# Attention: one ScalarE copy evacuates both transposed-probability banks; SwiGLU: the last block's hidden transposes move ahead of the previous block's second down panel

A Trainium2 kernel in raw Bass, reviewed for correctness before it was run.

## The reference

~~~python
import jax, jax.numpy as jnp
from jax import lax
import numpy as np
D_MODEL = 1024
BATCH = 1
SEQ = 256
DEPTH = 2
N_MIXERS = 2
N_HEADS = 16
N_KV_HEADS = 4
HEAD_DIM = D_MODEL // N_HEADS
GROUP = N_HEADS // N_KV_HEADS
QKV_DIM = (N_HEADS + 2 * N_KV_HEADS) * HEAD_DIM
WINDOW = 128
BLOCK = 128
ROPE_THETA = 10000.0
CONV_WIDTH = 31
CONV_HALF = CONV_WIDTH // 2
D_FF = 3584
N_EXPERTS = 8
TOP_K = 2
LN_EPS = 1e-5
N_EVEN = (DEPTH + 1) // 2
N_ODD = DEPTH // 2
DN_ALPHA = (2 * DEPTH) ** 0.25
DN_BETA = (8 * DEPTH) ** -0.25
NEG_INF = -1e30
kernel_name = 'hybrid_swa_conformer_moe_deepnorm'
def layer_norm(x, g, b):
    xf = x.astype(jnp.float32)
    mu = jnp.mean(xf, axis=-1, keepdims=True)
    var = jnp.mean(jnp.square(xf - mu), axis=-1, keepdims=True)
    y = (xf - mu) * lax.rsqrt(var + LN_EPS) * g.astype(jnp.float32) + b.astype(jnp.float32)
    return y.astype(x.dtype)
def rope(t, cos, sin):
    tf = t.astype(jnp.float32)
    t1, t2 = jnp.split(tf, 2, axis=-1)
    rot = jnp.concatenate([-t2, t1], axis=-1)
    return (tf * cos[None, :, None, :] + rot * sin[None, :, None, :]).astype(t.dtype)
def windowed_gqa(x, w_qkv, sink, w_o):
    B, S, _ = x.shape
    nb = S // BLOCK
    qkv = x @ w_qkv
    q, k, v = jnp.split(qkv, [N_HEADS * HEAD_DIM, (N_HEADS + N_KV_HEADS) * HEAD_DIM], axis=-1)
    q = q.reshape(B, S, N_HEADS, HEAD_DIM)
    k = k.reshape(B, S, N_KV_HEADS, HEAD_DIM)
    v = v.reshape(B, S, N_KV_HEADS, HEAD_DIM)
    pos = jnp.arange(S, dtype=jnp.float32)
    inv_freq = ROPE_THETA ** (-jnp.arange(0, HEAD_DIM, 2, dtype=jnp.float32) / HEAD_DIM)
    ang = pos[:, None] * inv_freq[None, :]
    ang = jnp.concatenate([ang, ang], axis=-1)
    cos, sin = jnp.cos(ang), jnp.sin(ang)
    q = rope(q, cos, sin).reshape(B, nb, BLOCK, N_KV_HEADS, GROUP, HEAD_DIM)
    k = rope(k, cos, sin)
    def band(t):
        tp = jnp.pad(t, ((0, 0), (BLOCK, BLOCK), (0, 0), (0, 0)))
        tp = tp.reshape(B, nb + 2, BLOCK, N_KV_HEADS, HEAD_DIM)
        return jnp.concatenate([tp[:, :-2], tp[:, 1:-1], tp[:, 2:]], axis=2)
    kb, vb = band(k), band(v)
    s = jnp.einsum('bnqkgd,bnjkd->bnkgqj', q, kb).astype(jnp.float32) * (HEAD_DIM ** -0.5)
    blk = jnp.arange(nb)[:, None, None] * BLOCK
    qpos = blk + jnp.arange(BLOCK)[None, :, None]
    kpos = blk - BLOCK + jnp.arange(3 * BLOCK)[None, None, :]
    valid = (jnp.abs(kpos - qpos) <= WINDOW) & (kpos >= 0) & (kpos < S)
    s = jnp.where(valid[None, :, None, None], s, NEG_INF)
    sk = sink.astype(jnp.float32).reshape(N_KV_HEADS, GROUP)[None, None, :, :, None, None]
    m = jnp.maximum(jnp.max(s, axis=-1, keepdims=True), sk)
    p = jnp.exp(s - m)
    p = p / (jnp.sum(p, axis=-1, keepdims=True) + jnp.exp(sk - m))
    o = jnp.einsum('bnkgqj,bnjkd->bnqkgd', p.astype(vb.dtype), vb)
    return o.reshape(B, S, N_HEADS * HEAD_DIM) @ w_o
def conformer_conv(x, pw1_w, pw1_b, dw_w, dw_b, norm_g, norm_b, pw2_w, pw2_b):
    h = x @ pw1_w + pw1_b
    a, g = jnp.split(h, 2, axis=-1)
    h = a * jax.nn.sigmoid(g)
    h = lax.conv_general_dilated(
        h, dw_w[:, None, :].astype(h.dtype), window_strides=(1,),
        padding=[(CONV_HALF, CONV_HALF)],
        dimension_numbers=('NWC', 'WIO', 'NWC'),
        feature_group_count=D_MODEL) + dw_b
    h = jax.nn.silu(layer_norm(h, norm_g, norm_b))
    return h @ pw2_w + pw2_b
def swiglu(x, w_gate, w_up, w_down):
    return (jax.nn.silu(x @ w_gate) * (x @ w_up)) @ w_down
def moe_swiglu(x, router, w_gate, w_up, w_down):
    B, S, D = x.shape
    xt = x.reshape(B * S, D)
    logits = (xt @ router).astype(jnp.float32)
    top_v, top_i = lax.top_k(logits, TOP_K)
    gates = jax.nn.softmax(top_v, axis=-1)
    combine = jnp.sum(jax.nn.one_hot(top_i, N_EXPERTS, dtype=jnp.float32) * gates[..., None], axis=1)
    y = jnp.zeros((B * S, D), jnp.float32)
    for e in range(N_EXPERTS):
        y = y + combine[:, e:e + 1] * swiglu(xt, w_gate[e], w_up[e], w_down[e]).astype(jnp.float32)
    return y.astype(x.dtype).reshape(B, S, D)
def setup_inputs(seed: int = 0) -> dict:
    key = jax.random.key(seed)
    ks = jax.random.split(key, 24)
    f32 = jnp.float32
    def nrm(k, shape, scale):
        return jax.random.normal(k, shape, f32) * scale
    d_in = D_MODEL ** -0.5
    w_qk = nrm(ks[1], (N_EVEN, D_MODEL, (N_HEADS + N_KV_HEADS) * HEAD_DIM), d_in)
    w_v = nrm(ks[2], (N_EVEN, D_MODEL, N_KV_HEADS * HEAD_DIM), d_in * DN_BETA)
    return {
        'x': jax.random.normal(ks[0], (BATCH, SEQ, D_MODEL), f32),
        'attn_w_qkv': jnp.concatenate([w_qk, w_v], axis=-1),
        'attn_sink': nrm(ks[3], (N_EVEN, N_HEADS), 0.5),
        'attn_w_o': nrm(ks[4], (N_EVEN, N_HEADS * HEAD_DIM, D_MODEL), d_in * DN_BETA),
        'conv_pw1_w': nrm(ks[5], (N_ODD, D_MODEL, 2 * D_MODEL), d_in),
        'conv_pw1_b': nrm(ks[6], (N_ODD, 2 * D_MODEL), 0.02),
        'conv_dw_w': nrm(ks[7], (N_ODD, CONV_WIDTH, D_MODEL), CONV_WIDTH ** -0.5),
        'conv_dw_b': nrm(ks[8], (N_ODD, D_MODEL), 0.02),
        'conv_norm_g': 1.0 + nrm(ks[9], (N_ODD, D_MODEL), 0.02),
        'conv_norm_b': nrm(ks[10], (N_ODD, D_MODEL), 0.02),
        'conv_pw2_w': nrm(ks[11], (N_ODD, D_MODEL, D_MODEL), d_in * DN_BETA),
        'conv_pw2_b': nrm(ks[12], (N_ODD, D_MODEL), 0.02),
        'ffn_w_gate': nrm(ks[13], (N_EVEN, D_MODEL, D_FF), d_in),
        'ffn_w_up': nrm(ks[14], (N_EVEN, D_MODEL, D_FF), d_in),
        'ffn_w_down': nrm(ks[15], (N_EVEN, D_FF, D_MODEL), D_FF ** -0.5 * DN_BETA),
        'moe_router': nrm(ks[16], (N_ODD, D_MODEL, N_EXPERTS), d_in),
        'moe_w_gate': nrm(ks[17], (N_ODD, N_EXPERTS, D_MODEL, D_FF), d_in),
        'moe_w_up': nrm(ks[18], (N_ODD, N_EXPERTS, D_MODEL, D_FF), d_in),
        'moe_w_down': nrm(ks[19], (N_ODD, N_EXPERTS, D_FF, D_MODEL), D_FF ** -0.5 * DN_BETA),
        'ln_mix_g': 1.0 + nrm(ks[20], (DEPTH, D_MODEL), 0.02),
        'ln_mix_b': nrm(ks[21], (DEPTH, D_MODEL), 0.02),
        'ln_ffn_g': 1.0 + nrm(ks[22], (DEPTH, D_MODEL), 0.02),
        'ln_ffn_b': nrm(ks[23], (DEPTH, D_MODEL), 0.02),
    }
def reference(x, attn_w_qkv, attn_sink, attn_w_o, conv_pw1_w, conv_pw1_b, conv_dw_w, conv_dw_b,
              conv_norm_g, conv_norm_b, conv_pw2_w, conv_pw2_b, ffn_w_gate, ffn_w_up, ffn_w_down,
              moe_router, moe_w_gate, moe_w_up, moe_w_down, ln_mix_g, ln_mix_b, ln_ffn_g, ln_ffn_b):
    for i in range(DEPTH):
        j = i // N_MIXERS
        if i % N_MIXERS == 0:
            mix = windowed_gqa(x, attn_w_qkv[j], attn_sink[j], attn_w_o[j])
        else:
            mix = conformer_conv(x, conv_pw1_w[j], conv_pw1_b[j], conv_dw_w[j], conv_dw_b[j],
                                 conv_norm_g[j], conv_norm_b[j], conv_pw2_w[j], conv_pw2_b[j])
        x = layer_norm(DN_ALPHA * x + mix, ln_mix_g[i], ln_mix_b[i])
        if i % 2 == 0:
            ffn = swiglu(x, ffn_w_gate[j], ffn_w_up[j], ffn_w_down[j])
        else:
            ffn = moe_swiglu(x, moe_router[j], moe_w_gate[j], moe_w_up[j], moe_w_down[j])
        x = layer_norm(DN_ALPHA * x + ffn, ln_ffn_g[i], ln_ffn_b[i])
    return x
_drawn_inputs = setup_inputs
def setup_inputs(seed=0):
    import zlib
    import numpy as np
    out = dict(_drawn_inputs(seed))
    spreads = {}
    factors = {'attn_sink': 34.743,
     'conv_pw1_b': 8.0,
     'conv_dw_b': 6.663,
     'conv_norm_g': 8.0,
     'conv_norm_b': 22.55,
     'conv_pw2_b': 2.709}
    for name, (base, spread) in spreads.items():
        noise = np.random.default_rng([zlib.crc32(name.encode()), seed]).standard_normal(out[name].shape)
        drawn = base * np.exp(spread * noise) if base else spread * noise
        out[name] = __import__('jax').numpy.asarray(drawn.astype(out[name].dtype))
    for name, factor in factors.items():
        out[name] = (out[name] * factor).astype(out[name].dtype)
    return out
~~~

## The kernel before

This version passed the check below.

Parts that the change does not touch are left out, as marked.

~~~python
from contextlib import ExitStack
import concourse.bass as bass
from concourse import mybir
import numpy as np
P = 128
D = 1024
T = 256
TT = T // P
KT = D // P
HEADS, KV, HD = 16, 4, 64
PAIRS = HEADS // 2
QT = PAIRS + KV // 2
TAPS, HALF_TAPS = 31, 15
FF = 3584
FB = FF // 512
EXPERTS = 8
BANK = 512
PANEL = 2048
RAW, SPLIT = 7, 3
PER_FFN = 6 * FB
LN_EPS = 1e-5
ALPHA = 4.0 ** 0.25
DVE_EARLY, DVE_LATE, POOL_TILE, PE_TILES = (0, 1, 2), (4,), 3, (5, 6, 7)
TAP_GROUP = 4
EARLY_TAPS = 10
N_QKV = 0
N_WO = N_QKV + 6
N_FFN = N_WO + 4
N_PW1 = N_FFN + PER_FFN
N_PW2 = N_PW1 + 8
N_MOE = N_PW2 + 4
C_ID, C_TRI, C_ONE, C_IOTA = 0, 128, 256, 384
C_MASK = C_IOTA + 256
C_COS = C_MASK + 512
C_SIN = C_COS + TT * 32
C_NSIN = C_SIN + TT * 32
C_END = C_NSIN + TT * 32
def build(nc, x, attn_w_qkv, attn_sink, attn_w_o, conv_pw1_w, conv_pw1_b, conv_dw_w, conv_dw_b,
# ... lines 39 to 43 left out
    ALU, ACT, AX = mybir.AluOpType, mybir.ActivationFunctionType, mybir.AxisListType
    ctx = ExitStack()
    def sb(name, shape, dt=fp32, where=ctx):
        return where.enter_context(nc.sbuf_tensor(name, shape, dt))
    def sem(name):
        return ctx.enter_context(nc.semaphore(name))
    with ctx:
# ... lines 51 to 53 left out
        X = sb("X", [P, TT, D])
# ... lines 55 to 64 left out
        psum = ctx.enter_context(nc.psum_tensor("psum", [P, 8, BANK], fp32))
# ... lines 66 to 76 left out
        probs = sb("probs", [P, 3, 4, T], where=attn)
        pT = sb("pT", [P, 2, 2, TT, T], where=attn)
        row_max = sb("row_max", [P, 3, 4], where=attn)
        neg_max = sb("neg_max", [P, 3, 4], where=attn)
# ... lines 81 to 118 left out
        top_idx_f = sb("top_idx_f", [P, TT, EXPERTS])
        gate_arg = sb("gate_arg", [P, TT])
        gate_exp = sb("gate_exp", [P, TT])
        gates = sb("gates", [P, TT, 2])
        combine = sb("combine", [P, TT, EXPERTS + 1])
        combine2 = sb("combine2", [P, TT, EXPERTS])
        chosen = sb("chosen", [P, TT, EXPERTS])
        chosen2 = sb("chosen2", [P, TT, EXPERTS])
        slot = sb("slot", [P, TT, EXPERTS + 1])
        two_tiles = sb("two_tiles", [1, EXPERTS], i32)
        landed = [sem(f"landed{i}") for i in range(RAW)]
        hi_ready = sem("hi_ready")
        lo_ready = sem("lo_ready")
        panel_used = sem("panel_used")
        x_in = [sem(f"x_in{half}") for half in range(2)]
        ident_in = sem("ident_in")
        consts_in = sem("consts_in")
        sink_in = sem("sink_in")
        gb_in = sem("gb_in")
        conv_in = sem("conv_in")
        router_in = sem("router_in")
        out_done = sem("out_done")
        dve_done = sem("dve_done")
        half_set = sem("half_set")
        x_ready = sem("x_ready")
        half_summed = sem("half_summed")
        var_ready = sem("var_ready")
        rstd_ready = sem("rstd_ready")
        xT_psum, xT_hi_ready, xT_lo_ready = sem("xT_psum"), sem("xT_hi_ready"), sem("xT_lo_ready")
        rope_terms, rope_added, v_ready = sem("rope_terms"), sem("rope_added"), sem("v_ready")
        qkT_psum, qkT_act, qkT_dve = sem("qkT_psum"), sem("qkT_act"), sem("qkT_dve")
        scores, masked, maxed, exped = sem("scores"), sem("masked"), sem("maxed"), sem("exped")
        probs_ready = sem("probs_ready")
        pT_psum, pT_act, pT_dve = sem("pT_psum"), sem("pT_act"), sem("pT_dve")
        o_psum, o_hi, o_lo = sem("o_psum"), sem("o_hi"), sem("o_lo")
        silu_done, h_ready = sem("silu_done"), sem("h_ready")
        hT_psum, hT_hi_ready, hT_lo_ready = sem("hT_psum"), sem("hT_hi_ready"), sem("hT_lo_ready")
        pads_zero, conv_colsT, taps_ready = sem("pads_zero"), sem("conv_colsT"), sem("taps_ready")
        sig_done, glu_done = sem("sig_done"), sem("glu_done")
        diag_ready, diag_used = sem("diag_ready"), sem("diag_used")
        conv_act, conv_dve, conv_pool = sem("conv_act"), sem("conv_dve"), sem("conv_pool")
        conv_late = sem("conv_late")
        pool_term_ready = sem("pool_term_ready")
        mean_psum, centred, squared, cvar_psum = sem("mean_psum"), sem("centred"), sem("squared"), sem("cvar_psum")
        cvar_ready, crstd_ready, scaled = sem("cvar_ready"), sem("crstd_ready"), sem("scaled")
        crstd_diag, crstd_psum = sem("crstd_diag"), sem("crstd_psum")
        act_out, z_hi, z_lo = sem("act_out"), sem("z_hi"), sem("z_lo")
        x_scaled = sem("x_scaled")
        logits_psum, gate_arg_ready, gate_exp_ready = sem("logits_psum"), sem("gate_arg_ready"), sem("gate_exp_ready")
        chosen_ready, slot_psum, routed = sem("chosen_ready"), sem("slot_psum"), sem("routed")
        moe_zero = sem("moe_zero")
        rx_act, rx_dve = sem("rx_act"), sem("rx_dve")
        x_hi_ready, x_lo_ready, pick_ready = sem("x_hi_ready"), sem("x_lo_ready"), sem("pick_ready")
        xg_psum, xg_hi_ready, xg_lo_ready = sem("xg_psum"), sem("xg_hi_ready"), sem("xg_lo_ready")
        ye_hi_ready, ye_lo_ready = sem("ye_hi_ready"), sem("ye_lo_ready")
        pickT_psum, pickT_ready = sem("pickT_psum"), sem("pickT_ready")
        scattered, y_added = sem("scattered"), sem("y_added")
        assert PER_FFN % RAW == 0 and PER_FFN % SPLIT == 0
        dmas_before = [0] * (N_MOE + 1)
        seen = [0] * RAW
        for n in range(N_MOE):
            seen[n % RAW] += 2 if N_WO <= n < N_WO + 4 else 1
            dmas_before[n] = seen[n % RAW]
        def number_of(n0, per, e):
            return n0 if e is None else e * per + n0
        def number(n0, e):
            return number_of(n0, PER_FFN, e)
# ... lines 186 to 195 left out
        def ffn_panels():
            for j in range(FB):
                for kind in ("gate", "up"):
                    for half in range(2):
                        yield kind, j, half
                if j:
                    for half in range(2):
                        yield "down", j - 1, half
            for half in range(2):
                yield "down", FB - 1, half
        FFN_AT = {what: k for k, what in enumerate(ffn_panels())}
        G_B, U_B, Y_B = (0, 1), (2, 3), ((4, 5), (6, 7))
        XT_BANK = (4, 4, 0, 4)
        def gather_bank(turn, i):
            return 2 * i if isinstance(turn, int) else (0, 0, 2, 2)[i]
        def bank(i, a=0, b=BANK):
            return psum[:, i, a:b]
        def heads_view(ap):
            return ap.rearrange("p (h s d) -> p h s d", s=2, d=HD // 2)
# ... lines 215 to 220 left out
        def _(sp):
# ... lines 222 to 226 left out
            def load_ffn(first, e, w_gate, w_up, w_down):
                for k, (kind, j, half) in enumerate(ffn_panels()):
                    if kind == "down":
                        src, dst = tall(w_down, 2 * j + half), raw_as(first + k, 2)
                    else:
# ... lines 232 to 265 left out
        def _(pool):
# ... lines 267 to 274 left out
            for c in range(3):
                for tt in range(TT):
# ... lines 277 to 280 left out
                    if c == 2:
                        o = roped[:, tt, PAIRS:QT, :].rearrange("p a n -> p (a n)")
                    else:
                        a = a.rearrange("p (b g d) -> p b g d", b=2, d=HD)
# ... lines 285 to 338 left out
        def _(act):
# ... lines 340 to 345 left out
                for b in range(4):
                    act.wait_ge(xT_psum, 4 * r + b + 1)
                    nc.scalar.activation(xT_hi[:, 2 * b:2 * b + 2, :].rearrange("p k t -> p (k t)"),
                                         bank(XT_BANK[r] + b),
                                         ACT.Copy).then_inc(xT_hi_ready, 1)
            round_xT(0)
            for n in range(6):
                round_panel(n)
            for tt in range(TT):
                act.wait_ge(rope_terms, 5 + tt)
                nc.scalar.activation(v[:, tt, :], bank(4 + tt, 256), ACT.Copy).then_inc(v_ready, 1)
            round_panel(N_WO)
            for b in (0, 2, 4):
                act.wait_ge(qkT_psum, b + 1)
                nc.scalar.activation(qkT[:, 2 * b:2 * b + 2, :].rearrange("p k t -> p (k t)"), bank(b),
                                     ACT.Copy).then_inc(qkT_act, 1)
            round_panel(N_WO + 1)
            round_panel(N_WO + 2)
            for s in range(PAIRS + 2):
                if s < PAIRS:
                    k = s % 3
                    act.wait_ge(maxed, s + 1)
                    if s >= 3:
                        act.wait_ge(probs_ready, s - 2)
                    for i in range(4):
                        nc.scalar.activation(probs[:, k, i, :], probs[:, k, i, :], ACT.Exp,
                                             bias=neg_max[:, k, i:i + 1], accum_out=row_sum[:, k, i:i + 1])
                    nc.scalar.activation(sink_exp[:, k, :], sink_arg[:, k, :], ACT.Exp).then_inc(exped, 1)
                if 1 <= s < PAIRS + 1:
                    j = s - 1
                    act.wait_ge(pT_psum, j + 1)
                    if j >= 2:
                        act.wait_ge(o_psum, j - 1)
                    nc.scalar.activation(pT[:, j % 2, 0, :, :].rearrange("p k t -> p (k t)"), bank(4),
                                         ACT.Copy).then_inc(pT_act, 1)
                if s >= 2:
                    j = s - 2
                    act.wait_ge(o_psum, j + 1)
                    nc.scalar.activation(xT_hi[:, j, :], bank(6 + j % 2, 0, T), ACT.Copy).then_inc(o_hi, 1)
            round_panel(N_WO + 3)
            round_panel(N_FFN)
            round_xT(1)
            def swiglu(first, e, nt, q0):
                def q(j):
                    return number_of(q0 + j, FB, e)
                def panel(kind, j, half):
                    if e is None and kind == "gate" and j == 0 and half == 0:
                        return
                    round_panel(first + FFN_AT[kind, j, half], e)
                def round_hT(j):
                    act.wait_ge(hT_psum, q(j) + 1)
                    nc.scalar.activation(hT_hi[:, 0:nt].rearrange("p t k n -> p t (k n)"), psum[:, 2:2 + nt, :],
                                         ACT.Copy).then_inc(hT_hi_ready, 1)
                for j in range(FB):
                    if j or e is None:
                        panel("gate", j, 0)
                        panel("gate", j, 1)
                    if j:
                        round_hT(j - 1)
                    panel("up", j, 0)
                    panel("up", j, 1)
                    act.wait_ge(panel_used, number(first + FFN_AT["gate", j, 1] + 1, e))
                    if e is not None or j:
                        act.wait_ge(h_ready, q(j))
                    nc.scalar.activation(h_silu[:, 0:nt, :], psum[:, 0:nt, :], ACT.Silu).then_inc(silu_done, 1)
                    if e is not None and j == 1:
                        act.wait_ge(pickT_psum, e + 1)
                        nc.scalar.activation(pickT[:, :, :].rearrange("p s t -> p (s t)"), bank(4),
                                             ACT.Copy).then_inc(pickT_ready, 1)
                    if j:
                        panel("down", j - 1, 0)
                        panel("down", j - 1, 1)
                if e is not None:
                    copy_gathered(e + 1, 0)
                panel("down", FB - 1, 0)
                round_hT(FB - 1)
                if e is not None:
                    copy_gathered(e + 1, 1)
                panel("down", FB - 1, 1)
                if e is not None:
                    round_panel(first + PER_FFN, e)
# ... lines 427 to 430 left out
                    nc.scalar.activation(ye_hi[:, 0:nt, :].rearrange("p s (k n) -> p (s k) n", k=2),
                                         psum[:, 4:4 + 2 * nt, :], ACT.Copy).then_inc(ye_hi_ready, 1)
            def copy_gathered(turn, i):
                act.wait_ge(xg_psum, turn * 4 + (i + 1))
# ... lines 435 to 501 left out
            with act.Fori(0, EXPERTS) as e:
                both_tiles = act.value_load(two_tiles[0:1, bass.ds(e, 1)], min_val=0, max_val=1)
                with act.If(both_tiles > 0):
                    swiglu(N_MOE, e, TT, FB)
                with act.Else():
                    swiglu(N_MOE, e, 1, FB)
        @block.vector
        def _(dve):
# ... lines 510 to 552 left out
            mask = consts[:, C_MASK:C_MASK + 512].unsqueeze(1).broadcast_to([P, 2, 512])
            for s in range(PAIRS + 3):
                if s < PAIRS:
                    k = s % 3
                    dve.wait_ge(scores, s + 1)
                    if s >= 3:
                        dve.wait_ge(pT_psum, s - 2)
                    for b in range(2):
                        nc.vector.scalar_tensor_tensor(
                            probs[:, k, 2 * b:2 * b + 2, :].rearrange("p q t -> p (q t)"), bank(2 * (s % 2) + b),
                            HD ** -0.5, mask[:, 0, :], ALU.mult, ALU.add).then_inc(masked, 1)
                    for b in range(2):
                        dve.wait_ge(masked, 2 * s + b + 1)
                        last = nc.vector.reduce_max(row_max[:, k, 2 * b:2 * b + 2], probs[:, k, 2 * b:2 * b + 2, :], AX.X)
                    step(last)
                    first = (2 * (s // 4)) * 4 + s % 4
                    by_head = lambda t: t[:, k, :].rearrange("p (b q) -> p b q", b=2)
                    sinks = lambda t: t[:, first:first + 5:4].unsqueeze(2).broadcast_to([P, 2, 2])
                    step(nc.vector.scalar_tensor_tensor(by_head(neg_max), by_head(row_max), -1.0, sinks(neg_sink),
                                                        ALU.mult, ALU.min))
                    nc.vector.tensor_tensor(by_head(sink_arg), by_head(neg_max), sinks(sink), ALU.add).then_inc(maxed, 1)
                if s == 0:
                    rest_panel(N_WO + 1)
                if 1 <= s < PAIRS + 1:
                    j = s - 1
                    k = j % 3
                    dve.wait_ge(exped, j + 1)
                    step(nc.vector.tensor_tensor(denom[:, k, :], row_sum[:, k, :], sink_exp[:, k, :], ALU.add))
                    step(nc.vector.reciprocal(inv_denom[:, k, :], denom[:, k, :]))
                    for i in range(4):
                        last = nc.vector.tensor_scalar(probs[:, k, i, :], probs[:, k, i, :],
                                                       inv_denom[:, k, i:i + 1], None, ALU.mult)
                    last.then_inc(probs_ready, 1)
                if 2 <= s < PAIRS + 2:
                    j = s - 2
                    dve.wait_ge(pT_psum, j + 1)
                    if j >= 2:
                        dve.wait_ge(o_psum, j - 1)
                    nc.vector.tensor_copy(pT[:, j % 2, 1, :, :].rearrange("p k t -> p (k t)"),
                                          bank(5)).then_inc(pT_dve, 1)
                if s >= 3:
                    j = s - 3
                    dve.wait_ge(o_hi, j + 1)
                    nc.vector.tensor_tensor(xT_lo[:, j, :], bank(6 + j % 2, 0, T), xT_hi[:, j, :].bitcast(fp32),
                                            ALU.subtract).then_inc(o_lo, 1)
            for n in range(N_WO + 2, N_WO + 4):
                rest_panel(n)
            rest_panel(N_FFN)
            def layer_norm(i, mix, alpha, wait_half):
                halves = [slice(512 * k, 512 * k + 512) for k in range(2)]
                dve.wait_ge(gb_in, 32 * (i + 1))
                for tt in range(TT):
                    source = (lambda k: mix(tt, k)) if alpha is None else (lambda k: X[:, tt, halves[k]])
                    for k, s in enumerate(halves):
                        wait_half(tt, k)
                        if alpha is not None:
                            nc.vector.scalar_tensor_tensor(X[:, tt, s], X[:, tt, s], alpha, mix(tt, k),
                                                           ALU.mult, ALU.add).then_inc(dve_done, 1)
                            steps[0] += 1
                    for k, s in enumerate(halves):
                        if alpha is not None:
                            dve.wait_ge(dve_done, steps[0] - 1)
                        nc.vector.bn_stats(stats[:, tt, k, :], source(k)).then_inc(dve_done, 1)
                        steps[0] += 1
                    dve.wait_ge(dve_done, steps[0])
                    step(nc.vector.bn_aggr(mean_var[:, tt, :], stats[:, tt, :, :].rearrange("p k s -> p (k s)")))
                    nc.vector.tensor_scalar(var_eps[:, tt:tt + 1], mean_var[:, tt, 1:2], LN_EPS, None,
                                            ALU.add).then_inc(var_ready, 1)
                    for k, s in enumerate(halves):
                        nc.vector.scalar_tensor_tensor(X[:, tt, s], source(k), mean_var[:, tt, 0:1],
                                                       ln_gb[:, 0, s], ALU.subtract, ALU.mult).then_inc(dve_done, 1)
                        steps[0] += 1
                    dve.wait_ge(rstd_ready, 2 * i + tt + 1)
# ... lines 626 to 630 left out
                return lambda tt, k: dve.wait_ge(panel_used, panels) if tt and k else \
                    dve.wait_ge(half_summed, 3 * i + 2 * tt + k + 1)
            layer_norm(0, lambda tt, k: bank(2 * tt + k), ALPHA, summed(0, N_WO + 4))
            rest_xT(1)
            def swiglu(first, e, nt, q0):
                def q(j):
                    return number_of(q0 + j, FB, e)
                def panel(kind, j, half):
                    if e is None and kind == "gate" and j == 0 and half == 0:
                        return
                    rest_panel(first + FFN_AT[kind, j, half], e)
                def rest_hT(j):
                    dve.wait_ge(hT_hi_ready, q(j) + 1)
                    flat = lambda t: t[:, 0:nt].rearrange("p t k n -> p t (k n)")
                    nc.vector.tensor_tensor(flat(hT_lo), psum[:, 2:2 + nt, :], flat(hT_hi).bitcast(fp32),
                                            ALU.subtract).then_inc(hT_lo_ready, 1)
                for j in range(FB):
                    if j or e is None:
                        panel("gate", j, 0)
                        panel("gate", j, 1)
                    if j:
                        rest_hT(j - 1)
                    if e is not None and j == 1:
                        add_scattered(e, 0)
                    panel("up", j, 0)
                    if e is not None and j == 1:
                        add_scattered(e, 1)
                    panel("up", j, 1)
                    if e is not None and j == 2:
                        dve.wait_ge(pickT_psum, e + 1)
                        one_hot(bass.ds(e + 1, 1))
                    if j:
                        panel("down", j - 1, 0)
                        panel("down", j - 1, 1)
                    dve.wait_ge(panel_used, number(first + FFN_AT["up", j, 1] + 1, e))
                    dve.wait_ge(silu_done, q(j) + 1)
                    if e is not None or j:
                        dve.wait_ge(hT_psum, q(j))
                    nc.vector.tensor_tensor(h[:, 0:nt, :], h_silu[:, 0:nt, :], psum[:, 2:2 + nt, :],
                                            ALU.mult).then_inc(h_ready, 1)
                if e is not None:
                    copy_gathered(e + 1, 0)
                panel("down", FB - 1, 0)
                rest_hT(FB - 1)
                if e is not None:
                    copy_gathered(e + 1, 1)
                panel("down", FB - 1, 1)
                if e is not None:
                    rest_panel(first + PER_FFN, e)
                    copy_gathered(e + 1, 2)
                    rest_panel(first + PER_FFN + 1, e)
                    copy_gathered(e + 1, 3)
                    dve.wait_ge(ye_hi_ready, e + 2)
                    rows = lambda t: t[:, 0:nt, :].rearrange("p s (k n) -> p (s k) n", k=2)
                    nc.vector.tensor_tensor(rows(ye_lo), psum[:, 4:4 + 2 * nt, :], rows(ye_hi).bitcast(fp32),
                                            ALU.subtract).then_inc(ye_lo_ready, 1)
            def copy_gathered(turn, i):
                dve.wait_ge(xg_psum, turn * 4 + (i + 1))
                nc.vector.tensor_copy(xg_lo[:, 2 * i:2 * i + 2, :].rearrange("p k t -> p (k t)"),
                                      bank(gather_bank(turn, i) + 1)).then_inc(xg_lo_ready, 1)
            def one_hot(e):
                for tt in range(TT):
                    last = nc.vector.tensor_scalar(pick[:, tt, :], consts[:, C_IOTA:C_IOTA + T], slot[:, tt, e], None,
                                                   ALU.is_equal)
                last.then_inc(pick_ready, 1)
            def add_scattered(e, tt):
                dve.wait_ge(scattered, e * 2 + (tt + 1))
                for k in range(2):
                    s = slice(512 * k, 512 * k + 512)
                    gate = combine[:, tt, e:e + 1] if e is EXPERTS else combine[:, tt, bass.ds(e, 1)]
                    dve.wait_ge(y_added, e * 4 + 1)
                    nc.vector.scalar_tensor_tensor(y_acc[:, tt, s], bank(4 + 2 * tt + k), gate, y_acc[:, tt, s],
                                                   ALU.mult, ALU.add).then_inc(y_added, 1)
            swiglu(N_FFN, None, TT, 0)
# ... lines 705 to 778 left out
            dve.wait_ge(cvar_psum, 1)
            nc.vector.tensor_scalar(cv_var[:, :], psum[:, 5:8:2, 0], LN_EPS, None, ALU.add).then_inc(cvar_ready, 1)
            dve.wait_ge(crstd_ready, 1)
            for tt in range(TT):
# ... lines 783 to 835 left out
            step(nc.vector.tensor_scalar(slot[:, :, 0:EXPERTS], slot[:, :, 0:EXPERTS], -1.0, None, ALU.add))
            nc.vector.tensor_scalar(two_tiles[0:1, :], psum[0:1, 4, 0:EXPERTS], P + 0.5, None,
                                    ALU.is_gt).then_inc(routed, 1)
            one_hot(slice(0, 1))
# ... lines 840 to 842 left out
            with dve.Fori(0, EXPERTS) as e:
                both_tiles = dve.value_load(two_tiles[0:1, bass.ds(e, 1)], min_val=0, max_val=1)
                with dve.If(both_tiles > 0):
                    swiglu(N_MOE, e, TT, FB)
                with dve.Else():
                    swiglu(N_MOE, e, 1, FB)
            for tt in range(TT):
                add_scattered(EXPERTS, tt)
# ... lines 851 to 853 left out
        def _(pe):
# ... lines 855 to 858 left out
            def both(hi, lo, *at):
                return hi[at], lo[at]
            def panel(n0, a, b):
                return w_hi[:, n0 % SPLIT, a:b], w_lo[:, n0 % SPLIT, a:b]
            def wide_panel(n0, e, half, banks, lhs):
                pe.wait_ge(lo_ready, number(n0 + 1, e))
                for tt, b in enumerate(banks):
                    for kk in range(4):
                        last = three_passes(bank(b), lhs(4 * half + kk, tt), panel(n0, 512 * kk, 512 * kk + 512),
                                            half == 0 and kk == 0, half == 1 and kk == 3)
                return last.then_inc(panel_used, 1)
            def tall_tile(n0, tt, pair, lhs, start, stop):
                last = []
                for k, b in enumerate(pair):
                    for kk in range(2):
                        at = D * kk + 512 * k
                        ins = three_passes(bank(b), lhs(kk, tt), panel(n0, at, at + 512),
                                           start and kk == 0, stop and kk == 1)
                    last.append(ins)
# ... lines 878 to 919 left out
                pe.wait_ge(xT_lo_ready, 4 * r + 2 + 2 * half)
            pe.wait_ge(ident_in, 16)
            transpose_x(0)
            for c in range(3):
                for half in range(2):
                    wait_xT(0, half)
                    wide_panel(N_QKV + 2 * c + half, None, half, (2 * c, 2 * c + 1), x_cols)
            pe.wait_ge(v_ready, 2)
            pe.wait_ge(rope_added, 6)
            for b in range(QT // 2):
                for j in (2 * b, 2 * b + 1):
                    for tt in range(TT):
                        at = (j % 2) * T + tt * P
                        last = nc.tensor.transpose(bank(b, at, at + P), roped[:, tt, j, :], ident)
                last.then_inc(qkT_psum, 1)
            pe.wait_ge(qkT_act, 3)
            pe.wait_ge(qkT_dve, 2)
            for s in range(PAIRS + 3):
                if s < PAIRS:
                    if s >= 2:
                        pe.wait_ge(masked, 2 * (s - 1))
                    for b in range(2):
                        for qb in range(TT):
                            rows = slice(HD * b, HD * b + HD)
                            last = nc.tensor.matmul(bank(2 * (s % 2) + b, qb * T, qb * T + T),
                                                    qkT[rows, s, qb * P:qb * P + P], qkT[rows, PAIRS + s // 4, :],
                                                    start=True, stop=True)
                    last.then_inc(scores, 1)
                if 2 <= s < PAIRS + 2:
                    j = s - 2
                    pe.wait_ge(probs_ready, j + 1)
                    if j:
                        pe.wait_ge(pT_act, j)
                        pe.wait_ge(pT_dve, j)
                    for b in range(2):
                        for kt in range(TT):
                            for qb in range(TT):
                                at = kt * T + qb * P
                                last = nc.tensor.transpose(bank(4 + b, at, at + P),
                                                           probs[:, j % 3, 2 * b + qb, kt * P:kt * P + P], ident)
                    last.then_inc(pT_psum, 1)
                if s >= 3:
                    j = s - 3
                    pe.wait_ge(pT_act, j + 1)
                    pe.wait_ge(pT_dve, j + 1)
                    if j >= 2:
                        pe.wait_ge(o_lo, j - 1)
                    for kt in range(TT):
                        for b in range(2):
                            kv = 2 * (j // 4) + b
                            last = nc.tensor.matmul(psum[HD * b:HD * b + HD, 6 + j % 2, 0:T],
                                                    v[:, kt, kv * HD:kv * HD + HD], pT[:, j % 2, b, kt, :],
                                                    start=kt == 0, stop=kt == 1)
                    last.then_inc(o_psum, 1)
            pe.wait_ge(o_lo, PAIRS)
            pe.wait_ge(masked, 2 * PAIRS)
            x_tiles = [lambda kk, tt, i=i: x_cols(2 * i + kk, tt) for i in range(4)]
            for i in range(2):
                tall_panel(N_WO + i, None, ((0, 1), (2, 3)), x_tiles[i], i == 0)
            last_tall_panels(N_WO + 2, ((0, 1), (2, 3)), x_tiles[2], x_tiles[3])
            transpose_x(1)
            def swiglu(first, e, nt, q0, lhs):
                gb, ub, yb = G_B[:nt], U_B[:nt], Y_B[:nt]
                def q(j):
                    return number_of(q0 + j, FB, e)
                def hidden(half):
                    return lambda kk, tt: (hT_hi[:, tt, 2 * half + kk, :], hT_lo[:, tt, 2 * half + kk, :])
                def down(j, half):
                    if half == 0:
                        pe.wait_ge(hT_lo_ready, q(j) + 1)
                    tall_panel(first + FFN_AT["down", j, half], e, yb, hidden(half), j == 0 and half == 0,
                               j == FB - 1 and half == 1)
                for j in range(FB):
                    last_block = e is not None and j == FB - 1
                    if e is not None or j:
                        pe.wait_ge(silu_done, q(j))
                    for half in range(2):
                        if e is None and j == 0:
                            wait_xT(1, half)
                        elif e is not None and j == 0:
                            pe.wait_ge(xg_hi_ready, e * 4 + (2 + 2 * half))
                            pe.wait_ge(xg_lo_ready, e * 4 + (2 + 2 * half))
                        wide_panel(first + FFN_AT["gate", j, half], e, half, gb, lhs)
                    if e is not None and j == 1:
                        pe.wait_ge(y_added, e * 4 + 3)
                        for st in range(TT):
                            for tt in range(TT):
                                last = nc.tensor.transpose(bank(4, st * T + tt * P, st * T + tt * P + P),
                                                           pick[:, tt, st * P:st * P + P].bitcast(fp32), ident)
                        last.then_inc(pickT_psum, 1)
                    if e is not None or j:
                        pe.wait_ge(hT_lo_ready, q(j))
                    for half in range(2):
                        wide_panel(first + FFN_AT["up", j, half], e, half, ub, lhs)
                    if e is not None and j == 1:
                        pe.wait_ge(pickT_ready, e + 2)
                        pe.wait_ge(y_added, e * 4 + 5)
                    if j:
                        down(j - 1, 0)
                        if last_block:
                            pe.wait_ge(silu_done, q(j) + 1)
                            gather(e + 1, 0)
                        down(j - 1, 1)
                    if e is not None and j == 0:
                        pe.wait_ge(ye_lo_ready, e + 1)
                        pe.wait_ge(pickT_ready, e + 1)
                        scatter()
                    pe.wait_ge(h_ready, q(j) + 1)
                    for tt in range(nt):
                        for kk in range(4):
                            last = nc.tensor.transpose(bank(ub[tt], kk * P, kk * P + P), h[:, tt, kk * P:kk * P + P],
                                                       ident)
                    last.then_inc(hT_psum, 1)
                if e is None:
                    pe.wait_ge(hT_lo_ready, FB)
                    last_tall_panels(first + PER_FFN - 2, yb, hidden(0), hidden(1))
                    return
                gather(e + 1, 1)
                down(FB - 1, 0)
                gather(e + 1, 2)
                down(FB - 1, 1)
                gather(e + 1, 3)
            def gather(turn, i):
                if isinstance(turn, int):
                    pe.wait_ge(pick_ready, 1)
                elif i:
                    pe.wait_ge(xg_hi_ready, turn * 4 + i)
                    pe.wait_ge(xg_lo_ready, turn * 4 + i)
                else:
                    pe.wait_ge(pick_ready, turn + 1)
                for b, part in enumerate((xT_hi, xT_lo)):
                    rows = part[:, :, :].rearrange("p k t -> p (k t)")
                    for kk in range(2):
                        for tt in range(TT):
                            at = tt * D + (2 * i + kk) * P
                            last = nc.tensor.matmul(bank(gather_bank(turn, i) + b, kk * T, kk * T + T),
                                                    rows[:, at:at + P], pick[:, tt, :],
                                                    start=tt == 0, stop=tt == 1)
                last.then_inc(xg_psum, 1)
            def scatter():
                for tt in range(TT):
                    for k in range(2):
                        for st in range(TT):
                            for part in (ye_hi, ye_lo):
                                last = nc.tensor.matmul(bank(4 + 2 * tt + k), pickT[:, st, tt * P:tt * P + P],
                                                        part[:, st, 512 * k:512 * k + 512],
                                                        start=st == 0 and part is ye_hi, stop=st == 1 and part is ye_lo)
# ... lines 1067 to 1077 left out
            for i in range(4):
# ... lines 1079 to 1083 left out
                for half in range(2):
# ... lines 1085 to 1087 left out
                    for m, b in enumerate(banks):
                        for kk in range(4):
                            at = 512 * kk + P * m
                            kt = 4 * half + kk
                            last = three_passes(bank(b, 0, T), panel(n0, at, at + P),
                                                (xT_hi[:, kt, :], xT_lo[:, kt, :]),
                                                half == 0 and kk == 0, half == 1 and kk == 3)
# ... lines 1095 to 1161 left out
            with pe.Fori(0, EXPERTS) as e:
                both_tiles = pe.value_load(two_tiles[0:1, bass.ds(e, 1)], min_val=0, max_val=1)
                with pe.If(both_tiles > 0):
                    swiglu(N_MOE, e, TT, FB, g_cols)
                with pe.Else():
                    swiglu(N_MOE, e, 1, FB, g_cols)
            pe.wait_ge(ye_lo_ready, EXPERTS + 1)
            pe.wait_ge(pickT_ready, EXPERTS + 1)
            scatter()
_INS = ['x', 'attn_w_qkv', 'attn_sink', 'attn_w_o', 'conv_pw1_w', 'conv_pw1_b', 'conv_dw_w', 'conv_dw_b',
# ... lines 1172 to 1191 left out
def kernel(**inputs):
# ... lines 1193 to 1196 left out
    for name in _INS:
        a = np.ascontiguousarray(inputs[name])
        arrays[f"in_{name}_dram"] = a
        args.append(nc.dram_tensor(f"in_{name}_dram", a.shape, mybir.dt.from_np(a.dtype), kind="ExternalInput").ap())
    c = shape_constants()
    arrays["shape_consts_dram"] = c
    args.append(nc.dram_tensor("shape_consts_dram", c.shape, mybir.dt.float32, kind="ExternalInput").ap())
    args.append(nc.dram_tensor("out_0_dram", (1, T, D), mybir.dt.float32, kind="ExternalOutput").ap())
# ... lines 1205 to 1208 left out
~~~

## The change

In attention, the two PSUM banks of transposed probabilities now leave through a single ScalarE activation over `psum[:, 4:6, :]`, which takes a copy and a semaphore away from VectorE. In the SwiGLU body, the last hidden block's product and transposes come before the second down panel of the block before it. VectorE defers that panel's low part until after it has written `h`, and TensorE runs the panel's matmuls after the transposes. The rounding of the last hidden block should then overlap with matmuls rather than leave TensorE idle.

~~~diff
--- before.py
+++ after.py
@@ -148,9 +148,9 @@
         rope_terms, rope_added, v_ready = sem("rope_terms"), sem("rope_added"), sem("v_ready")
         qkT_psum, qkT_act, qkT_dve = sem("qkT_psum"), sem("qkT_act"), sem("qkT_dve")
         scores, masked, maxed, exped = sem("scores"), sem("masked"), sem("maxed"), sem("exped")
         probs_ready = sem("probs_ready")
-        pT_psum, pT_act, pT_dve = sem("pT_psum"), sem("pT_act"), sem("pT_dve")
+        pT_psum, pT_act = sem("pT_psum"), sem("pT_act")
         o_psum, o_hi, o_lo = sem("o_psum"), sem("o_hi"), sem("o_lo")
         silu_done, h_ready = sem("silu_done"), sem("h_ready")
         hT_psum, hT_hi_ready, hT_lo_ready = sem("hT_psum"), sem("hT_hi_ready"), sem("hT_lo_ready")
         pads_zero, conv_colsT, taps_ready = sem("pads_zero"), sem("conv_colsT"), sem("taps_ready")
@@ -375,9 +375,9 @@
                     j = s - 1
                     act.wait_ge(pT_psum, j + 1)
                     if j >= 2:
                         act.wait_ge(o_psum, j - 1)
-                    nc.scalar.activation(pT[:, j % 2, 0, :, :].rearrange("p k t -> p (k t)"), bank(4),
+                    nc.scalar.activation(pT[:, j % 2, :, :, :].rearrange("p b k t -> p b (k t)"), psum[:, 4:6, :],
                                          ACT.Copy).then_inc(pT_act, 1)
                 if s >= 2:
                     j = s - 2
                     act.wait_ge(o_psum, j + 1)
@@ -582,15 +582,8 @@
                     for i in range(4):
                         last = nc.vector.tensor_scalar(probs[:, k, i, :], probs[:, k, i, :],
                                                        inv_denom[:, k, i:i + 1], None, ALU.mult)
                     last.then_inc(probs_ready, 1)
-                if 2 <= s < PAIRS + 2:
-                    j = s - 2
-                    dve.wait_ge(pT_psum, j + 1)
-                    if j >= 2:
-                        dve.wait_ge(o_psum, j - 1)
-                    nc.vector.tensor_copy(pT[:, j % 2, 1, :, :].rearrange("p k t -> p (k t)"),
-                                          bank(5)).then_inc(pT_dve, 1)
                 if s >= 3:
                     j = s - 3
                     dve.wait_ge(o_hi, j + 1)
                     nc.vector.tensor_tensor(xT_lo[:, j, :], bank(6 + j % 2, 0, T), xT_hi[:, j, :].bitcast(fp32),
@@ -660,15 +653,18 @@
                         dve.wait_ge(pickT_psum, e + 1)
                         one_hot(bass.ds(e + 1, 1))
                     if j:
                         panel("down", j - 1, 0)
-                        panel("down", j - 1, 1)
+                        if j < FB - 1:
+                            panel("down", j - 1, 1)
                     dve.wait_ge(panel_used, number(first + FFN_AT["up", j, 1] + 1, e))
                     dve.wait_ge(silu_done, q(j) + 1)
                     if e is not None or j:
                         dve.wait_ge(hT_psum, q(j))
                     nc.vector.tensor_tensor(h[:, 0:nt, :], h_silu[:, 0:nt, :], psum[:, 2:2 + nt, :],
                                             ALU.mult).then_inc(h_ready, 1)
+                    if j == FB - 1:
+                        panel("down", j - 1, 1)
                 if e is not None:
                     copy_gathered(e + 1, 0)
                 panel("down", FB - 1, 0)
                 rest_hT(FB - 1)
@@ -949,9 +945,8 @@
                     j = s - 2
                     pe.wait_ge(probs_ready, j + 1)
                     if j:
                         pe.wait_ge(pT_act, j)
-                        pe.wait_ge(pT_dve, j)
                     for b in range(2):
                         for kt in range(TT):
                             for qb in range(TT):
                                 at = kt * T + qb * P
@@ -960,9 +955,8 @@
                     last.then_inc(pT_psum, 1)
                 if s >= 3:
                     j = s - 3
                     pe.wait_ge(pT_act, j + 1)
-                    pe.wait_ge(pT_dve, j + 1)
                     if j >= 2:
                         pe.wait_ge(o_lo, j - 1)
                     for kt in range(TT):
                         for b in range(2):
@@ -1018,9 +1012,10 @@
                         down(j - 1, 0)
                         if last_block:
                             pe.wait_ge(silu_done, q(j) + 1)
                             gather(e + 1, 0)
-                        down(j - 1, 1)
+                        if j < FB - 1:
+                            down(j - 1, 1)
                     if e is not None and j == 0:
                         pe.wait_ge(ye_lo_ready, e + 1)
                         pe.wait_ge(pickT_ready, e + 1)
                         scatter()
@@ -1029,8 +1024,10 @@
                         for kk in range(4):
                             last = nc.tensor.transpose(bank(ub[tt], kk * P, kk * P + P), h[:, tt, kk * P:kk * P + P],
                                                        ident)
                     last.then_inc(hT_psum, 1)
+                    if j == FB - 1:
+                        down(j - 1, 1)
                 if e is None:
                     pe.wait_ge(hT_lo_ready, FB)
                     last_tall_panels(first + PER_FFN - 2, yb, hidden(0), hidden(1))
                     return
~~~

## The check

The check is the build for the chip, then a run in the instruction-level simulator with its race detector on. The run must end, and the outputs must be finite and agree with the reference within bounds. The ways it can end:

A. it passes
B. a data race: two accesses to the same memory (SBUF, PSUM or DRAM) that nothing orders, a PSUM bank conflict among them
C. a semaphore race: a wait that different increments can meet, or an increment or clear that is not ordered with a wait and can change what the wait sees
D. deadlock or hang: instructions wait on each other for ever, whether the build finds the cycle, the simulator stops, or the run times out
E. NaN or inf turns up in an output or on the way
F. wrong values: finite, but they differ from the reference by more than the check allows
G. a read of memory that was never written or still holds another tile's data, or an access out of bounds
H. the build refuses the kernel: no space, an operand or instruction that the hardware rules do not allow, or a check of the builder such as low-precision accumulation
I. the chip stops the program with an error

## The review, before the run

**Attention copy.** ScalarE now reads banks 4 and 5 after `act.wait_ge(pT_psum, j + 1)` and writes `pT[:, j % 2]`. Input and output are both [128, 2, 512].
- Bank reuse: the next transposes wait `pT_act, j`, which now covers both banks. Safe.
- `pT` slot reuse: `act.wait_ge(o_psum, j - 1)` covers the matmuls that read this slot two turns earlier. Safe.
- Readers: the output matmuls wait `pT_act, j + 1`. No visible wait on `pT_dve` remains.
- Progress: ScalarE trip s needs the transposes from TensorE trip s+1. Those need `probs_ready` s from VectorE trip s and `pT_act` s-1 from ScalarE trip s-1. There is no cycle.
- First use of banks 4 and 5: `v_ready`, `qkT_act` and `qkT_dve` still precede it.

**Panel order in SwiGLU.** Panels are still split and consumed in `ffn_panels` order. In the dense FFN with j = 6 the local indices are gate 34, 35; up 36, 37; down(5) 38, 39; down(6) 40, 41. With `N_FFN` = 10 the global numbers are 44 to 51.
- VectorE makes the low part of panel 49 after `h_ready`. TensorE uses that panel after the transposes, which need only `h_ready`. There is no cycle.
- In the MoE, `gather(e + 1, 0)` still comes before the transposes. ScalarE rounds down(5,1) before it waits in `copy_gathered`. No deadlock there either.
- PSUM: the transposes write banks 2 and 3, while down accumulates in banks 4 to 7. Moving the transposes disturbs no open accumulation.

**hT_hi and hT_lo: the least trusted place.** These buffers have no block index. `hidden` reads `hT_hi[:, tt, 2 * half + kk, :]`, and every `round_hT(j)` writes the same `hT_hi[:, 0:nt]`.

Before the change, TensorE issued `down(j - 1, 0)` and `down(j - 1, 1)`, then the transposes of block j with `last.then_inc(hT_psum, 1)`. Matmuls complete in program order, so `act.wait_ge(hT_psum, q(j) + 1)` also meant that every read of block j-1 had finished. That was the only guard against overwriting.

At j = 6, `hT_psum` is now incremented before `down(5, 1)` reads indices 2 and 3 of block 5. ScalarE's `round_hT(6)` waits for `hT_psum` 7 in the dense FFN, then overwrites `hT_hi`. Other orderings that might save it:
- `panel("down", FB - 1, 0)` comes first in ScalarE's stream and rounds panel 50. With three split slots it must follow the use of panel 47, so `panel_used` 48, which is up(6,1). The reads in question belong to panel 49, which raises the count to 50.
- In the MoE, `copy_gathered(e + 1, 0)` waits on a gather issued before the transposes, so it gives no order.
- `hT_lo` is written by `rest_hT(6)` after `hT_hi_ready`. VectorE has produced panel 49's low part by then, but it has not waited for TensorE to use it.

The write-after-read pair is therefore unordered on both buffers, and it already occurs in the dense FFN. The overlap is also likely in time. Panel 49's matmuls must wait for a 2048-column fp32 subtraction on VectorE that starts only after `h`, while ScalarE can begin overwriting as soon as the eight transposes end. Without the detector, part of block 5's down product would probably use block 6's hidden values.

One repair is a wait on panel 49's `panel_used` before ScalarE's `round_hT(FB - 1)`. VectorE's write would then be covered through `hT_hi_ready`.

**Other points.** `h` and `h_silu` reuse is unchanged. `dve.wait_ge(hT_psum, q(j))` still protects `h`. The numerics are otherwise the same.

Chances: A 3%, B 90%, C 1%, D 2%, E 0.5%, F 3%, G 0%, H 0.5%, I 0%.

Forecast: B

## The result

The version failed with a data race.

~~~text
RaceCondition: Single-core race (core 0)
WRITE(hT_hi) without proper synchronization with prior op READ(hT_hi) which is PE instruction #1420, but this WRITE is only synchronized with PE instructions through #1412.
Prior Instruction I-4985 :  PE Matmult out=[dt.float32@psum_set+2560:[[4096, 128], [1, 512]]] in=[dt.float32r@w_lo_set+2560:[[6144, 128], [1, 512]], dt.float32r@hT_hi_set+256:[[1024, 128], [1, 128]]] start_tensor_calc=False stop_tensor_calc=False tile_size=(128, 128) tile_position=(0, 0) 
Current Instruction I-872 : ACT Activation wait:S[hT_psum]>=7 out=[dt.float32r@hT_hi_set:[[1024, 128], [1, 1024]]] in=[dt.float32@psum_set+1024:[[4096, 128], [1, 1024]], 0, 1, 0] func=ActivationFunctionType.Copy  update:S[hT_hi_ready]++1
~~~

## The repair

A later version passed the same check. Against the failing version:

~~~diff
--- before.py
+++ after.py
@@ -648,28 +648,25 @@
                     panel("up", j, 0)
                     if e is not None and j == 1:
                         add_scattered(e, 1)
                     panel("up", j, 1)
                     if e is not None and j == 2:
                         dve.wait_ge(pickT_psum, e + 1)
                         one_hot(bass.ds(e + 1, 1))
                     if j:
                         panel("down", j - 1, 0)
-                        if j < FB - 1:
-                            panel("down", j - 1, 1)
+                        panel("down", j - 1, 1)
                     dve.wait_ge(panel_used, number(first + FFN_AT["up", j, 1] + 1, e))
                     dve.wait_ge(silu_done, q(j) + 1)
                     if e is not None or j:
                         dve.wait_ge(hT_psum, q(j))
                     nc.vector.tensor_tensor(h[:, 0:nt, :], h_silu[:, 0:nt, :], psum[:, 2:2 + nt, :],
                                             ALU.mult).then_inc(h_ready, 1)
-                    if j == FB - 1:
-                        panel("down", j - 1, 1)
                 if e is not None:
                     copy_gathered(e + 1, 0)
                 panel("down", FB - 1, 0)
                 rest_hT(FB - 1)
                 if e is not None:
                     copy_gathered(e + 1, 1)
                 panel("down", FB - 1, 1)
                 if e is not None:
                     rest_panel(first + PER_FFN, e)
@@ -1007,32 +1004,29 @@
                         wide_panel(first + FFN_AT["up", j, half], e, half, ub, lhs)
                     if e is not None and j == 1:
                         pe.wait_ge(pickT_ready, e + 2)
                         pe.wait_ge(y_added, e * 4 + 5)
                     if j:
                         down(j - 1, 0)
                         if last_block:
                             pe.wait_ge(silu_done, q(j) + 1)
                             gather(e + 1, 0)
-                        if j < FB - 1:
-                            down(j - 1, 1)
+                        down(j - 1, 1)
                     if e is not None and j == 0:
                         pe.wait_ge(ye_lo_ready, e + 1)
                         pe.wait_ge(pickT_ready, e + 1)
                         scatter()
                     pe.wait_ge(h_ready, q(j) + 1)
                     for tt in range(nt):
                         for kk in range(4):
                             last = nc.tensor.transpose(bank(ub[tt], kk * P, kk * P + P), h[:, tt, kk * P:kk * P + P],
                                                        ident)
                     last.then_inc(hT_psum, 1)
-                    if j == FB - 1:
-                        down(j - 1, 1)
                 if e is None:
                     pe.wait_ge(hT_lo_ready, FB)
                     last_tall_panels(first + PER_FFN - 2, yb, hidden(0), hidden(1))
                     return
                 gather(e + 1, 1)
                 down(FB - 1, 0)
                 gather(e + 1, 2)
                 down(FB - 1, 1)
                 gather(e + 1, 3)
~~~

## Which parts matter

Each of these was run through the same check:

- only the part of the repair at lines 657 to 658 (from `if j < FB - 1:`) of the failing version: failed with a data race ("RaceCondition: Single-core race (core 0) / READ(raw) without proper synchronization with prior op WRITE(raw) that updates landed0 to 160, but this READ only waited on landed0 >= 144. The prior op is SDMA packets on HWDGE queue of SP (qSPDynamicHW) engines 0,1,2,3,4,5,6,7,8,9,10,11,12,13,14,15 (#64 on engine 0). / Prior Instruction I-166 :  SP DMACopy wait:S[lo_ready]>=50 out=[dt.float32@raw_set:[[14336, 128], [512, 4], [1, 512]]] in=[dt.float32@in_conv_pw1_w_dram_set+1536:[[2048, 128], [262144, 4], [1, 512]]] queue=qSPDynamicHW mode=Copy oob_is_err=True ")
- only the part of the repair at lines 1028 to 1029 (from `if j == FB - 1:`) of the failing version: deadlocked ("DeadlockException: Deadlock detected! / simulate(): machine quiescent with 33 timeline(s) still parked — deadlock: /   core 0 I-174: parked on SemWait { wait: SyncWait { sync_type: semaphore, id: 108, ant_name: Some("lo_ready"), wait_mode: sem_ge_imm, wait_value: Some(54), wait_reg: None }, receive_overhead_ns: 0 }")
- the repair without its part at lines 657 to 658 (from `if j < FB - 1:`) of the failing version: deadlocked ("DeadlockException: Deadlock detected! / simulate(): machine quiescent with 41 timeline(s) still parked — deadlock: /   core 0 I-207: parked on SemWait { wait: SyncWait { sync_type: semaphore, id: 108, ant_name: Some("lo_ready"), wait_mode: sem_ge_reg, wait_value: None, wait_reg: Some("SP_tmp_204") }, receive_overhead_ns: 0 }")
- the repair without its part at lines 665 to 666 (from `if j == FB - 1:`) of the failing version: failed with a data race ("RaceCondition: Single-core race (core 0) / READ(raw) without proper synchronization with prior op WRITE(raw) that updates landed0 to 160, but this READ only waited on landed0 >= 144. The prior op is SDMA packets on HWDGE queue of SP (qSPDynamicHW) engines 0,1,2,3,4,5,6,7,8,9,10,11,12,13,14,15 (#64 on engine 0). / Prior Instruction I-166 :  SP DMACopy wait:S[lo_ready]>=50 out=[dt.float32@raw_set:[[14336, 128], [512, 4], [1, 512]]] in=[dt.float32@in_conv_pw1_w_dram_set+1536:[[2048, 128], [262144, 4], [1, 512]]] queue=qSPDynamicHW mode=Copy oob_is_err=True ")
- the repair without its part at lines 1016 to 1017 (from `if j < FB - 1:`) of the failing version: deadlocked ("DeadlockException: Deadlock detected! / simulate(): machine quiescent with 33 timeline(s) still parked — deadlock: /   core 0 I-174: parked on SemWait { wait: SyncWait { sync_type: semaphore, id: 108, ant_name: Some("lo_ready"), wait_mode: sem_ge_imm, wait_value: Some(54), wait_reg: None }, receive_overhead_ns: 0 }")
- only the part of the repair at lines 665 to 666 (from `if j == FB - 1:`) of the failing version: failed with a data race, as before

## Why

**Fault.** `hT_hi` has no block index: every `round_hT(j)` writes the same `hT_hi[:, 0:nt]`. The only wait inside `round_hT` before that write is `act.wait_ge(hT_psum, q(j) + 1)`. In the old order TensorE issued both down panels of block j-1 before the transposes of block j. A count of q(j) + 1 on `hT_psum` therefore also meant that all reads of block j-1 were finished. The change puts `if j == FB - 1:` with `down(j - 1, 1)` after `last.then_inc(hT_psum, 1)`. At j = 6 the increment comes before the reads of block 5's second half.

**The message, decoded.**
- `S[hT_psum]>=7` is q(6) + 1 in the dense FFN, where q0 = 0.
- The read at `hT_hi_set+256` is tt = 0, index 2 of [tt, 4, 128], so half 1, kk 0.
- `w_lo_set+2560` is 2048 + 512: split slot 1, column 512. Panel 49, down(5,1), has 49 % 3 = 1.
- `psum_set+2560` is bank 5, the second bank of tt 0's pair.

So the read is a matmul of `down(5, 1)`. The write is ordered with TensorE "through #1412". If #1412 is the last transpose and each `three_passes` emits three matmuls, k = 0 takes #1413 to #1418 and #1420 is the second pass of k = 1, kk = 0. The bodies of `three_passes` and `tall_panel` are left out, but the operands agree with this count.

**What the repair does.** It restores the old order on both engines. The TensorE lines (1016 to 1017 and 1028 to 1029) put `down(j - 1, 1)` before the transposes again, so `hT_psum` 7 covers its reads. This is a cure, because the write is again ordered after every read. The VectorE lines (657 to 658 and 665 to 666) put the low part of panel 49 back before `h`.

**What the partial runs show.** Each pair moves one call, so half a pair duplicates or drops it.
- Only 657 to 658, or the repair without 665 to 666: VectorE handles panel 49 twice. The first pass lets SP load panel 56 at `lo_ready` 50, into the same raw slot (49 and 56 are both 0 mod 7). In `dmas_before`, panel 49 is the ninth DMA on `landed0` (144) and panel 56 the tenth (160). The second pass waits only for 144, hence the race on `raw`. That is a new fault made by the split.
- Only 1028 to 1029, or the repair without 1016 to 1017: TensorE never uses panel 49, so `panel_used` loses an increment. In both runs I-174 is parked on `lo_ready` 54, which VectorE raises; the message does not name its engine, but by its number it is one of SP's loads (I-166, at `lo_ready` 50, is SP's). Which wait stopped VectorE is not printed.
- The repair without 657 to 658: VectorE skips panel 49, so `lo_ready` loses an increment. SP is parked on a register-held `lo_ready` wait.
- Only 665 to 666: VectorE skips panel 49 and TensorE still reads late; the run is listed as a data race, as before, and its message is not printed.

The attention merge and the removal of `pT_dve` are untouched by the repair and passed with it, so they have no part in the fault.

**Not settled.** Neither engine's pair was run alone. By reading, the TensorE pair would remove the race and the VectorE pair would not; not run. No message names `hT_lo` or an MoE trip, though the same order holds for both in the code.

## On a chip

Probably it would do harm: the architecture page of the Trainium skill says that engines run in parallel, synchronise only through semaphores, and that unsynchronised access to the same memory is a real hazard. By the code, ScalarE could replace block 5's hidden values while `down(5, 1)` is still reading them, which would give finite but wrong sums. Nothing shown was run on a chip, so how often the overlap would occur is open.

## The review in hindsight

The review was right in letter and cause. The deciding step was to ask what `hT_psum` had guaranteed beyond the transposes: "Matmuls complete in program order, so `act.wait_ge(hT_psum, q(j) + 1)` also meant that every read of block j-1 had finished." It then tried the other possible orderings with numbers: panel 50's rounding needs only `panel_used` 48, while the reads raise it to 50. The tool's operands match panel 49.

One sentence leaves a condition unsaid. It says ScalarE "can begin overwriting as soon as the eight transposes end", but by its own account the rounding of panel 50 stands before `round_hT(FB - 1)` in ScalarE's stream, so that must be done too. By the review's numbers that rounding does not wait for the reads, so it can be done by then, and the forecast does not depend on it.

Its proposed wait on panel 49's `panel_used` was not run; the repair that passed restored the old order instead. The claim about `hT_lo` follows from the code but was not reported by the tool.

## What to carry to other kernels

When a call moves past a semaphore increment on the same engine, list everything that the increment used to stand for through program order. Here a count raised by the transposes also released the hidden buffer that earlier matmuls read. When a call is moved by a guard in one place and an insertion in another, revert both together: each half alone repeats or drops a panel, and the halves that were run ended in a data race or a deadlock.
